# A change to a kernel

A Trainium2 kernel in raw Bass. Each change is traced through the code before it is run; then its result is given, and at the end why.

## The inputs

From the reference program:

~~~python
D_MODEL = 1024
BATCH = 1
SEQ = 512
DEPTH = 1
HEAD_DIM = 128
N_HEADS = D_MODEL // HEAD_DIM
GDN_HEADS = N_HEADS // 2
NSA_HEADS = N_HEADS - GDN_HEADS
GDN_WIDTH = GDN_HEADS * HEAD_DIM
NSA_WIDTH = NSA_HEADS * HEAD_DIM
GDN_CONV = 4
GDN_CHUNK = 64
CMP_BLOCK = 32
CMP_STRIDE = 16
SEL_BLOCK = 64
N_SELECT = 16
WINDOW = 512
Q_BLOCK = 128
D_FF = 2816
FFN_CONV = 3
N_GATES = 3
IN_SPLITS = (GDN_WIDTH, GDN_WIDTH, GDN_WIDTH, GDN_WIDTH, GDN_HEADS, GDN_HEADS,
             NSA_WIDTH, HEAD_DIM, HEAD_DIM, HEAD_DIM, HEAD_DIM, HEAD_DIM, HEAD_DIM,
             N_GATES * NSA_HEADS)
N_IN = 4 * GDN_WIDTH + 2 * GDN_HEADS + NSA_WIDTH + 6 * HEAD_DIM + N_GATES * NSA_HEADS
EPS = 1e-6
NEG_INF = -1e30
FORCE_BONUS = 1e4
CHUNK = 64
N_META = 16
META_PAD = (CHUNK - N_META % CHUNK) % CHUNK
RMS_EPS = 1e-6
GLA_HEADS = 4
GLA_DK = D_MODEL // 8
GLA_DV = D_MODEL // 4
GLA_GATE_RANK = 16
GLA_GATE_NORM = 16.0
GLA_QK = GLA_HEADS * GLA_DK
GLA_VW = GLA_HEADS * GLA_DV
def setup_inputs(seed=0):
    out = dict(first_inputs(seed))
    for name, value in second_inputs(seed + 1).items():
        if name != "x":
            out[name + "_2"] = value
    return out
def setup_inputs(seed=0):
    import zlib
    import numpy as np
    out = dict(_drawn_inputs(seed))
    spreads = {}
    factors = {'norm1_w': 4.274,
     'gdn_out_norm_w': 5.154,
     'nsa_q_norm_w': 8.0,
     'nsa_k_norm_cmp': 29.367,
     'nsa_k_norm_slc': 8.0,
     'nsa_k_norm_win': 8.0,
     'cmp_k_pos': 8.0,
     'cmp_v_pos': 61.259,
     'norm2_w': 3.692,
     'ffn_conv_b': 3.82,
     'gla_b_gate_2': 2.83,
     'gla_norm_w_2': 98.561,
     'ssd_d_2': 200.0,
     'ssd_norm_w_2': 182.304,
     'ln_final_w_2': 22.825,
     'ln_mix_w_2': 3.583,
     'ssd_conv_b_2': 32.753,
     'ln_ffn_w_2': 64.0}
    for name, (base, spread) in spreads.items():
        noise = np.random.default_rng([zlib.crc32(name.encode()), seed]).standard_normal(out[name].shape)
        drawn = base * np.exp(spread * noise) if base else spread * noise
        out[name] = __import__('jax').numpy.asarray(drawn.astype(out[name].dtype))
    for name, factor in factors.items():
        out[name] = (out[name] * factor).astype(out[name].dtype)
    return out
~~~

## The kernel

This version passes the check below. Parts that the changes do not touch are left out, as marked.

~~~python
import concourse.bass as bass
from concourse import mybir
from contextlib import ExitStack
F32 = mybir.dt.float32
R32 = mybir.dt.float32r
U32 = mybir.dt.uint32
ALU = mybir.AluOpType
ACT = mybir.ActivationFunctionType
AX = mybir.AxisListType
M, A_, S_ = ALU.mult, ALU.add, ALU.subtract
NEG = -1e30
EPS = 1e-6
class Mark:
    def __init__(self, name, sem, base):
        self.name, self.sem, self.base = name, sem, base
class Line:
    def __init__(self, e):
        self.e, self.met, self.sent, self.end = e, {}, {}, None
    def wait_ge(self, mark, v):
        v += mark.base
        if v > self.met.get(mark.sem.name, 0):
            self.e.wait_ge(mark.sem, v)
            self.met[mark.sem.name] = v
    def then_inc(self, ins, mark):
        ins.then_inc(mark.sem, 1)
        self.sent[mark.name] = self.sent.get(mark.name, 0) + 1
        self.end = (mark, self.sent[mark.name])
    def settle(self):
        self.wait_ge(*self.end)
CHAINS = [
    [("ada_w", 2), ("w1", 24), ("at_s", 48), ("kV_mm", 3), ("ff", 68), ("qk_mm", 12), ("glo_mm", 2), ("vt_mm", 16),
     ("gk_t", 4), ("up_mm", 8), ("dt_mm", 1), ("x_mm", 48), ("gb_mm", 8), ("usk", 12), ("us", 8), ("w2", 8),
     ("wq_mm", 16), ("sco_mm", 16), ("u_t", 128), ("v_mm", 63), ("vd", 8)],
    [("ada", 22), ("G_mm", 5), ("vm_mm", 4), ("gkd_mm", 4), ("t_mm", 16), ("ijw_mm", 4)],
    [("cmp_h", 4), ("tm_mm", 5), ("g0_mm", 26), ("co_mm", 4), ("gS0_mm", 4), ("dt_c", 2), ("dt_e", 1), ("z_mm", 32),
     ("ab_mm", 112)],
    [("u_mm", 15), ("at_t", 48), ("go_mm", 4), ("gat_mm", 4), ("tM_mm", 4)],
    [("u_all", 15), ("g1_mm", 26), ("wS_mm", 3), ("ga_mm", 16), ("tB_mm", 4)],
    [("me_mm", 1), ("cmp2", 2), ("dc_mm", 2), ("g2_mm", 26), ("go_all", 4), ("gS_mm", 16), ("tBm_mm", 4)],
    [("at_pv", 16), ("go_mm2", 8), ("ss_mm", 32)],
    [("g3_mm", 26), ("gsq_mm", 4), ("cb_mm", 4)],
    [("gall", 4), ("sg_mm", 16)],
    [("scv", 1), ("st_sq", 40)],
    [("hi", 32), ("sco", 16), ("ge_u", 128)],
    [("sc_end", 9), ("wex", 4), ("ph", 64)],
    [("cvs", 12), ("dc_a", 4), ("at_ex", 48), ("c_o", 4), ("fs", 22), ("qk_a", 4), ("vt", 16), ("ga", 16), ("pj_x",
     48), ("gbs", 8), ("mh", 8), ("stg", 112)],
    [("hid", 2), ("me_a", 2), ("g0_sc", 6), ("go_sq", 4), ("fhi", 22), ("gln", 2), ("ge", 8), ("oh", 8), ("dt_x",
     3), ("pj_z", 32)],
    [("me_sq", 1), ("u_sq", 15), ("at_pt", 48), ("go_rt", 4), ("ge_x", 4), ("cv2s", 24)],
    [("u_sr", 5), ("g1_sc", 6), ("go_hi", 4), ("gk_x", 4), ("pj_t", 16)],
    [("w1a", 10), ("g0_ex", 1), ("g2_sc", 6), ("go_c", 8), ("pj_tM", 4)],
# ... lines 53 to 59 stand in the diff
    [("mods", 1), ("nq", 32), ("wdf", 4), ("pl", 64)],
    [("h", 32), ("wsel", 4)],
    [("ve_end", 9), ("ijw", 4)],
    [("w1v", 2), ("blk", 2), ("u_rc", 5), ("at_mx", 48), ("state", 3), ("go_lo", 4), ("fg", 22), ("gcum", 1),
     ("gkn", 4), ("ol", 8), ("cv2", 24), ("ml", 8), ("ab", 112)],
    [("cv", 12), ("tm", 5), ("at_p", 48), ("c_vn", 3), ("flo", 22), ("ge_d", 4), ("dt_av", 1), ("xe", 32)],
    [("u_fin", 15), ("at_lo", 16), ("go_m", 4), ("rd", 16), ("gk_d", 4), ("ss", 32)],
    [("me_v", 2), ("kc", 2), ("me_h", 1), ("g0_dv", 20), ("ge_n", 4), ("pj_cb", 4)],
    [("dc_v", 3), ("g1_dv", 20), ("gk_c", 4), ("xd", 16)],
    [("g0_rd", 1), ("g2_dv", 20), ("gkd", 4), ("yi", 16)],
    [("g1_rd", 1), ("g3_dv", 20), ("gS0", 4), ("yp", 16)],
    [("g2_rd", 1), ("g3_rd", 1), ("gat", 4), ("yv", 16)],
    [("gS", 28), ("mrc", 4)],
    [("grc", 4), ("dgd", 4)],
    [("grs", 4), ("yl", 16)],
]
class Sems:
    def __init__(self, nc, ctx):
        self.made = {}
        for row in CHAINS:
            sem, base = ctx.enter_context(nc.semaphore(row[0][0])), 0
            for name, n in row:
                self.made[name] = Mark(name, sem, base)
                base += n
        self.nc, self.ctx = nc, ctx
    def __call__(self, name):
        if name not in self.made:
            self.made[name] = Mark(name, self.ctx.enter_context(self.nc.semaphore(name)), 0)
        return self.made[name]
def weave(*gens):
    gens = [[g, n, 0.0] for g, n in gens]
    while gens:
        for x in list(gens):
            x[2] += x[1]
            while x[2] >= 1:
                x[2] -= 1
                if next(x[0], 0) == 0:
                    gens.remove(x)
                    break
                yield
def together(*gens):
    for _ in weave(*gens):
        pass
def in_turn(*gens):
    alive = list(gens)
    while alive:
        for x in list(alive):
            if next(x, 0) == 0:
                alive.remove(x)
            yield
def ts(e, out, a, s1, op0, s2=None, op1=None):
    if op1 is None:
        return e.tensor_scalar(out, a, s1, None, op0)
    return e.tensor_scalar(out, a, s1, s2, op0, op1)
def stt(e, out, a, x, b, op0, op1):
    return e.scalar_tensor_tensor(out=out, in0=a, scalar=x, in1=b, op0=op0, op1=op1)
def bc(ap, n):
    a = ap.unsqueeze(2)
    return a.to_broadcast([a.shape[0], a.shape[1], n])
def rep(ap, n):
    a = ap.unsqueeze(1)
    return a.to_broadcast([a.shape[0], n, a.shape[2]])
def flat(ap):
    return ap.rearrange("p a b -> p (a b)")
def quad(ap):
    return ap.rearrange("p (a b) -> p a b", a=4)
CONST = {}
GT = 64
ND = 512 - GT
def const_array():
    import numpy as np
    CONST.clear()
    p = np.arange(128)[:, None]
    i = np.arange(128)[None, :]
    ch = (p // 64) == (i // 64)
    parts = [("ident", p == i), ("ones", np.ones((128, 128))), ("upper", p <= i),
             ("cum64", ch & (p <= i)), ("same64", ch)]
    for l in range(7):
        s = 1 << l
        low, high = (p, i) if l == 0 else (i, p)
# ... lines 140 to 149 left out
    parts.append(("iota", np.broadcast_to(i, (128, 128))))
# ... lines 151 to 214 left out
def _build(nc, D, ctx):
# ... lines 216 to 219 left out
    C = {k: cst[:, o:o + n] for k, (o, n) in CONST.items()}
# ... lines 221 to 239 left out
    ident = C["ident"]
# ... lines 241 to 258 left out
    with ExitStack() as ar:
# ... lines 260 to 280 left out
        with ExitStack() as a2:
# ... lines 282 to 285 left out
            PC = sb("PC", [32, 128], F32, a2)
# ... lines 287 to 375 left out
    with ExitStack() as ar:
        s_ = sb("s_", [128, 16, 128], F32, ar)
        sr = sb("sr", [128, 256], F32, ar)
        top = sb("top", [128, 16, 16], F32, ar)
# ... lines 380 to 383 left out
        paf = sb("paf", [128, 2, 128], F32, ar)
# ... lines 385 to 391 left out
    cand = eq = s_[:, :, :].rearrange("p (h x) k -> p h (x k)", h=8)
    with ExitStack() as ar:
# ... lines 394 to 406 left out
        fin = sb("fin", [128, 8, 512], F32, ar)
# ... lines 408 to 459 left out
    def end_sc(a):
        a.then_inc(a.e.activation(dots[:, 0:1], C["ones"][:, 0:1], ACT.Copy), s("sc_end"))
# ... lines 462 to 466 left out
    def mm(p, out, pairs, start=True, stop=True, check=True):
        for i, (l, r) in enumerate(pairs):
            ins = p.e.matmul(out, l, r, start=start and i == 0, stop=stop and i == len(pairs) - 1,
                             skip_group_check=not check)
        return ins
    def mm3(p, out, pairs, start=True, stop=True, check=True):
        each = []
        for (ah, al), (bh, bl) in pairs:
# ... lines 475 to 515 left out
    def column_sums(p, out, sq, start, stop=True):
        for j in range(4):
            ins = p.e.matmul(out[:, j:j + 1], sq[:, 128 * j:128 * j + 128], C["ones"][:, 0:1], start=start and j == 0,
                             stop=stop, skip_group_check=True)
        return ins
    def on_all_rows(p, out, r):
        for j in range(4):
            ins = p.e.matmul(out[:, 128 * j:128 * j + 128], r[:, j:j + 1].to_broadcast([128, 128]), ident, start=j == 0,
# ... lines 524 to 554 left out
    def norm_table(a):
        a.then_inc(a.e.activation(dots[:, 0:1], C["ones"][:, 0:1], ACT.Sqrt), s("sc"))
# ... lines 557 to 568 left out
    def norm_roots(a, i, src):
# ... lines 570 to 574 left out
        a.then_inc(a.e.activation(dots[:, 0:1], C["ones"][:, 0:1], ACT.Sqrt), s("sc"))
# ... lines 576 to 592 left out
    def norm_ve(v, i, src, wcol, shift=None, out=None):
# ... lines 594 to 603 left out
        for k in range(8):
            if out is not None:
                v.then_inc(stt(v.e, out[:, k, :], src[:, k, :], wcol[:, k:k + 1], bank[6][:, :], M, M), s("fin"))
# ... lines 607 to 632 left out
    def ada_pe(p, i):
        p.wait_ge(s("ada_sum"), ada_at[i])
        for j in range(2):
            c = 2 * i + j
            ins = mm(p, pm[:, c:c + 1], [(mod_acc(i)[:, 128 * j:128 * j + 128], C["ones"][:, 0:1])], check=False)
# ... lines 638 to 696 left out
    def units_pe(p, x):
# ... lines 698 to 700 left out
        for j in range(lo, hi):
# ... lines 702 to 705 left out
            else:
                ins = p.e.matmul(bank[7][0:T, c:c + 1], rs[j % 4][:, 0:T], C["ones"][:, 0:1], start=True, stop=True)
            p.then_inc(ins, s("u_mm"))
    def units_all(p, x):
        lo, hi = UNITS[x]
        p.wait_ge(s("u_sr"), x + 1)
        for j in range(lo, hi):
# ... lines 713 to 717 left out
            else:
                ins = p.e.matmul(bank[4 + j % 3][:, 0:T], ur[0:T, c:c + 1].to_broadcast([T, 128]), ident[0:T, 0:T],
# ... lines 720 to 767 left out
    def blocks_ve(v, c):
# ... lines 769 to 773 left out
        v.then_inc(v.e.tensor_tensor(blk[:, 0:16, :], src[:, :, 0:31], bc(pos[:, 0:16], 31), A_), s("ve"))
        v.then_inc(v.e.tensor_tensor(blk[:, 16:32, :], src[:, :, 1:32], bc(pos[:, 16:32], 31), A_), s("blk"))
# ... lines 776 to 779 left out
    def decay_pe(p):
# ... lines 781 to 783 left out
        p.then_inc(mm(p, bank[3][:, 0:16], [(C["upper"], g16)], check=False), s("dc_mm"))
        p.then_inc(mm(p, bank[3][:, 16:32], [(C["ones"], g16)], check=False), s("dc_mm"))
# ... lines 786 to 803 left out
    def decay_ve(v):
# ... lines 805 to 808 left out
        v.then_inc(v.e.tensor_tensor(u, gA, rep(cc["dtb1"], 4), A_), s("dc_v"))
# ... lines 810 to 813 left out
        v.then_inc(v.e.tensor_tensor(g, u, rep(nA[:, :], 4), M), s("dc_v"))
# ... lines 815 to 825 left out
    def meta_pe(p):
        p.wait_ge(s("me_sq"), 1)
        for k in range(8):
            ins = p.e.matmul(bank[7][:, 64:80], C["ones"], nmt[:, k, :], start=k == 0, stop=k == 7, skip_group_check=True)
# ... lines 830 to 1041 left out
    def lane_pe(p, j):
# ... lines 1043 to 1045 left out
        for i, what in enumerate(LANE):
# ... lines 1047 to 1052 left out
            elif what == "g":
                ins = four(p, ps, lambda h: [(sm["g"][:, j, h:h + 1].to_broadcast([128, 128]), C["upper"])])
            elif what == "beta":
                ins = four(p, ps, lambda h: [(sm["beta"][:, j, h:h + 1].to_broadcast([128, 128]), ident)])
# ... lines 1057 to 1106 left out
    def lane_ve(v, j):
        t, dv = chunk(j), s(f"g{j}_dv")
        ps = quad(bank[j][:, :])
        tt = v.e.tensor_tensor
# ... lines 1111 to 1113 left out
        for i, what in enumerate(LANE):
# ... lines 1115 to 1120 left out
            if what == "beta":
                v.then_inc(tt(AT, ps, Y, M), dv)
                v.then_inc(tt(Y, Y, rep(C["upper"], 4), M), s("ve"))
# ... lines 1124 to 1126 left out
            elif what == "qk":
# ... lines 1128 to 1130 left out
                v.then_inc(tt(XT, AT, rep(C["lvl0"], 4), M), s("ve"))
                v.settle()
                v.then_inc(tt(XT, rep(ident, 4), XT, S_), s(f"g{j}_rd"))
            elif what[0] == "Y":
                v.then_inc(tt(Y, ps, rep(C["lvl" + what[1]], 4), M), dv)
# ... lines 1136 to 1212 left out
        tt = v.e.tensor_tensor
# ... lines 1214 to 1266 left out
    def attn_pe(p):
        for n in range(51):
            if n < 48:
# ... lines 1270 to 1275 left out
                if br == 0:
                    ins = p.e.matmul(ps[:, 0:31], ident, C["cmpadd"][:, 31 * mt:31 * mt + 31], start=False, stop=True,
                                     skip_group_check=True)
                else:
                    ins = p.e.matmul(ps[:, L - 128:L], ident, C["causal"], start=False, stop=True, skip_group_check=True)
# ... lines 1281 to 1293 left out
            if n >= 5 and n % 3 == 2:
# ... lines 1295 to 1302 left out
                pairs = [(vcmp[0:31, :], PC[0:31, 0:128])]
                pairs += [(tm[:, j, 128 * b:128 * b + 128], PT[b][:, 128 * j:128 * j + 128])
                          for b in range(2) for j in range(mt + 1)]
                p.then_inc(mm(p, pm[:, 128:256], pairs, check=False), s("at_pv"))
# ... lines 1307 to 1337 left out
    def attn_ve(v):
# ... lines 1339 to 1343 left out
        for n in range(51):
# ... lines 1345 to 1347 left out
                v.then_inc(v.e.tensor_reduce(s4[:, 0:1], ps[:, 0:span_of(n)], AX.X, ALU.max), s("ve"))
                v.settle()
                v.then_inc(ts(v.e, s4[:, 1:2], s4[:, 0:1], -1e25, ALU.max, -SCL, M), s("at_mx"))
            if 1 <= n < 49:
# ... lines 1352 to 1360 left out
                if br == 0:
                    ins = stt(v.e, P[:, 0:31], P[:, 0:31], s4[:, 3:4], C["cmpmul"][:, 31 * mt:31 * mt + 31], M, M)
# ... lines 1363 to 1592 left out
                v.then_inc(v.e.tensor_copy(km[:, n - 4, :], ps[:, 0:16]), s("ve"))
# ... lines 1594 to 1634 left out
    def logs_ve(v):
# ... lines 1636 to 1643 left out
        for h in range(4):
            v.then_inc(v.e.tensor_tensor_scan(G[:, h, :], C["notfirst"], lt[:, 512 * h:512 * h + 512], 0.0, M, A_),
                       s("ve"))
        for h in range(4):
            ins = v.e.tensor_tensor_scan(Gm[:, h, :], C["ones"][:, 0:16], ltm[:, 16 * h:16 * h + 16], 0.0, M, A_)
# ... lines 1649 to 1665 left out
    def gprep_ve(v, h):
        tt = v.e.tensor_tensor
# ... lines 1668 to 1679 left out
        v.then_inc(v.e.tensor_copy(glg[h % 2][:, :].unsqueeze(2), by8(eG)[:, :, 63:64]), s("ve"))
        v.settle()
        v.then_inc(tt(by8(eN), Gh3[:, :, 63:64].to_broadcast([128, 8, 64]), Gh3, S_), s("ge_d"))
# ... lines 1683 to 1812 left out
    def gscan_ve(v):
# ... lines 1814 to 1820 left out
        for h in range(5):
# ... lines 1822 to 1826 left out
            if here:
                v.wait_ge(s("gkd_mm"), h + 1)
                v.then_inc(ts(v.e, kdt[:, 0, :], bank[2][:, :], C["col01"][:, 0:1], M), s("ve"))
                v.then_inc(ts(v.e, kdt[:, 1, :], bank[2][:, :], C["col01"][:, 1:2], M), s("gkd"))
# ... lines 1831 to 1964 left out
    def project_pe(p, T):
# ... lines 1966 to 1973 left out
        if T == 6:
            p.wait_ge(s("up"), 8)
            p.wait_ge(s("dt_av"), 1)
            p.then_inc(mm(p, bank[3][:, 0:160], [(C["cum64"], flat(av[:, :, :]))], check=False), s("dt_c"))
            p.then_inc(mm(p, bank[3][:, 160:320], [(C["same64"], flat(av[:, :, :]))], start=False, check=False), s("dt_c"))
            p.then_inc(mm(p, bank[5][:, 0:256], [(C["ones"], al2)]), s("dt_e"))
# ... lines 1980 to 2120 left out
    def project_ve(v, T):
        tt = v.e.tensor_tensor
# ... lines 2123 to 2147 left out
        if 20 <= T <= 80 and i == 0:
            v.wait_ge(s("cb_mm"), g)
            v.then_inc(tt(sets[(g - 1) % 2]["cb"][:, :, :], quad(bank[2][:, :]), rep(C["same64"], 4), M), s("pj_cb"))
    def decays_ve(v, T):
        tt = v.e.tensor_tensor
        x = dtx.rearrange("p (a b) -> p a b", a=5)
        a2 = al2.rearrange("p (a b) -> p a b", a=4)
        if T == 1:
# ... lines 2156 to 2159 left out
            v.then_inc(tt(dtt[:, 0:4, :], bank[4][:, 0:128].rearrange("p (a b) -> p a b", a=4), rep(cc["dtb2"], 4), A_),
                       s("ve"))
            v.then_inc(tt(dtt[0:16, 4, :], bank[4][0:16, 128:160], cc["dtb2"][0:16, :], A_), s("dt_v"))
        if T == 4:
# ... lines 2164 to 2167 left out
            v.then_inc(tt(av[:, 0:4, :], dtt[:, 0:4, :], rep(eac[:, 1, :], 4), M), s("ve"))
            v.then_inc(tt(av[0:16, 4, :], dtt[0:16, 4, :], eac[0:16, 1, :], M), s("ve"))
            v.settle()
            v.then_inc(ts(v.e, a2[:, :, 0:32], av[:, 0:4, :], C["col01"][:, 0:1], M), s("ve"))
            v.then_inc(ts(v.e, a2[:, :, 32:64], av[:, 0:4, :], C["col01"][:, 1:2], M), s("dt_av"))
        if T == 7:
            v.wait_ge(s("dt_c"), 2)
            v.then_inc(v.e.tensor_copy(flat(ac[:, :, :]), bank[3][:, 0:160]), s("ve"))
# ... lines 2176 to 2178 left out
        if T == 10:
# ... lines 2180 to 2183 left out
            v.then_inc(ts(v.e, t8[:, :, 0, :], x[:, 0:4, :], C["col01"][:, 0:1], M), s("ve"))
            v.then_inc(ts(v.e, t8[:, :, 1, :], x[:, 0:4, :], C["col01"][:, 1:2], M), s("ve"))
            v.then_inc(v.e.tensor_copy(te[:, 8, :], x[:, 4, :]), s("ve"))
    def scan_pe(p, t, o):
# ... lines 2188 to 2206 left out
        elif o == 0:
# ... lines 2208 to 2213 left out
            for q in range(2):
                for h in range(4):
                    hx = 8 * g + 4 * q + h
                    ins = mm(p, bank[3 + q][:, 128 * h:128 * h + 128],
                             [(av[:, j, hx:hx + 1].to_broadcast([128, 128]), C["cum64"])], start=h == 0, check=False)
# ... lines 2219 to 2281 left out
    def scan_ve(v, t, o):
# ... lines 2283 to 2285 left out
        tt = v.e.tensor_tensor
        def add(c):
# ... lines 2288 to 2291 left out
            v.then_inc(tt(by_h(s1), by_h(s0), bc(eal[:, c, hs], 64), M), s("ve"))
# ... lines 2293 to 2295 left out
        def weigh(c):
            if 8 * g + c >= 1:
                v.wait_ge(s("ss_mm"), 8 * g + c)
            v.then_inc(tt(by_h(xe[(c + 1) % 2][:, :]), by_h(xsg[:, j, :]), bc(te[:, c, hs], 64), M), s("xe"))
        if o == -3 and j == 0:
# ... lines 2301 to 2304 left out
            v.then_inc(tt(by_h(xe[0][0:16, :]), by_h(xsm), bc(te[0:16, 8, hs], 64), M), s("xe"))
# ... lines 2306 to 2317 left out
        elif o == 2:
            v.wait_ge(s("sge"), t + 1)
            v.then_inc(tt(sg[:, :, :], sg[:, :, :], rep(cb[:, j, :], 8), M), s("ve"))
            v.then_inc(tt(by_h(xd[:, :]), by_h(xsg[:, j, :]), bc(dtt[:, j, hs], 64), M), s("xd"))
        elif o == 3:
            v.wait_ge(s("pi_mm"), 8 * g + 2 * j + 2)
            v.then_inc(tt(by_h(yt[:, :]), by_h(bank[6][:, :]), bc(eac[:, j, hs], 64), M), s("yi"))
            if t:
                v.wait_ge(s("msq"), t)
            v.then_inc(tt(by_h(zt[:, :]), by_h(xsg[:, j, :]), bc(cc["dsk"][:, hs], 64), M), s("ve"))
# ... lines 2328 to 2344 left out
        elif o == 7 and j == 3:
# ... lines 2346 to 2348 left out
            v.then_inc(tt(dg[:, :, :], rep(ident, 4), bc(ms[:, 32 + 4 * g:36 + 4 * g], 128), M), s("dgd"))
# ... lines 2350 to 2440 left out
        tt = v.e.tensor_tensor
# ... lines 2442 to 2453 left out
            v.then_inc(tt(m, m, ya2[:, n, :], A_), s("gm"))
            if n:
                lower(n - 1)
            if n == 5:
                next_low(v, "upssd", 6)
        lower(7)
        next_low(v, "upssd", 7)
        v.wait_ge(s("x2"), 16)
        for n in range(8):
            v.wait_ge(s("w2"), n + 1)
            v.then_inc(tt(x2[:, n, :], x2[:, n, :], ob[n][:, :], A_), s("r2"))
            norm_add(v, 3, n - 1)
            if n in (1, 3, 5):
                next_low(v, "wout2", n // 2)
        norm_mean(v, 3)
        next_low(v, "wout2", 3)
        norm_ve(v, 3, x2, cc["lnffn"])
        end_ve(v)
    def score_pe(p):
        run(dense(p, "wq", 0, 16, 2, 8, hk, h_ready(3), lambda n: bank[n % 4][:, :],
                  lambda n: (s("pq"), n - 3) if n >= 4 else None, s("wq_mm"), 0))
        sk = take(p, "subk", 0)[:, 0:2048].rearrange("p (a n) -> p a n", a=16)
        p.wait_ge(s("pq"), 16)
        for j in range(4):
            for q in range(4):
                if j:
                    p.wait_ge(s("sco"), 4 * j + q - 3)
                for x in range(4):
                    n = 4 * q + x
                    ins = mm(p, bank[4 + q][:, 128 * x:128 * x + 128], [(pqT[:, n, 128 * j:128 * j + 128], sk[:, n, :])],
                             start=x == 0, check=False)
                p.then_inc(ins, s("sco_mm"))
        gone("subk", 0, s("sco_mm"), 16)
    def score_sc(a):
        for i in range(8):
            next_high(a, "wq", i)
        arrive(a, 8)
        a.wait_ge(s("xsp"), 32)
        for j in range(4):
            for q in range(4):
                a.wait_ge(s("sco_mm"), 4 * j + q + 1)
                if j >= 2:
                    a.wait_ge(s(f"ssp{j % 2}"), 16)
                a.then_inc(a.e.activation(ssg[j % 2][:, 512 * q:512 * q + 512], bank[4 + q][:, :], ACT.Copy), s("sco"))
        end_sc(a)
    def score_ve(v):
        arrive(v, 8)
        for n in range(16):
            v.wait_ge(s("wq_mm"), n + 1)
            v.then_inc(v.e.tensor_copy(pqT[:, n, :], bank[n % 4][:, :]), s("pq"))
            if n % 2:
                next_low(v, "wq", n // 2)
        end_ve(v)
    def top_idle():
        for _ in range(3 + 8 + 1 + 8 + 1 + 6 + 1):
            yield
    def top_sc(a, j):
        w3 = sel[:, 2, :].rearrange("p (h k) -> p h k", h=8)
        for _ in range(3 + 8 + 1 + 8 + 1 + 6):
            yield
        a.wait_ge(s("wdf"), j + 1)
        a.then_inc(a.e.activation(w3, w3, ACT.Exp), s("wex"))
        yield
    def top_ve(v, j):
        tt = v.e.tensor_tensor
        def top16(vals, idx, src, scratch):
            v.settle()
            v.then_inc(v.e.max(vals[:, 0:8], src), s("ve"))
            v.settle()
            v.then_inc(v.e.max_index(idx[:, 0:8], vals[:, 0:8], src), s("ve"))
            v.then_inc(v.e.match_replace(scratch, vals[:, 0:8], src, -3e38), s("ve"))
            v.settle()
            v.then_inc(v.e.max(vals[:, 8:16], scratch), s("ve"))
            v.settle()
            v.then_inc(v.e.max_index(idx[:, 8:16], vals[:, 8:16], scratch), s("ve"))
        for _ in range(3):
            yield
        v.wait_ge(s("sload"), 16 * (j + 1))
        for n in range(16):
            top16(top[:, n, :], tix[:, n, :], s_[:, n, :], sr[:, 0:128])
# ... lines 2534 to 2542 stand in the diff
        for h in range(8):
            top16(best[:, h, :], pix[:, h, :], cand[:, h, :], sr[:, :])
            yield
        for x, (op, by) in enumerate(((ALU.logical_shift_right, 4), (ALU.bitwise_and, 15))):
            v.settle()
            v.then_inc(ts(v.e, pa[:, :, :], pix[:, :, :], by, op), s("ve"))
            v.settle()
            v.then_inc(v.e.tensor_copy(paf[:, x, :], flat(pa[:, :, :])), s("ve"))
# ... lines 2551 to 2565 stand in the diff
            v.settle()
            v.then_inc(v.e.tensor_reduce(sel[:, c, :], eq[:, :, :].rearrange("p h (k a) -> p (h k) a", a=16), AX.X, A_),
                       s("seld"))
            yield
        w3 = sel[:, 2, :].rearrange("p (h k) -> p h k", h=8)
        v.then_inc(tt(w3, best[:, :, :], best[:, :, 0:1].to_broadcast([128, 8, 16]), S_), s("wdf"))
        v.wait_ge(s("wex"), j + 1)
        v.then_inc(v.e.tensor_reduce(red8[:, 0, :], w3, AX.X, A_), s("ve"))
        v.settle()
        v.then_inc(v.e.reciprocal(red8[:, 1, :], red8[:, 0, :]), s("ve"))
        v.settle()
        v.then_inc(tt(w3, w3, bc(red8[:, 1, :], 16), M), s("wsel"))
        if j == 0:
            v.then_inc(stt(v.e, gsel[0:GT, 0, :], sel[0:GT, 0, :], 128.0, sel[0:GT, 1, :], M, A_), s("gsel"))
            v.wait_ge(s("wsel"), 1)
            v.then_inc(v.e.tensor_copy(gsel[0:GT, 1, :].bitcast(F32), sel[0:GT, 2, :]), s("gsel"))
        yield
    def top_sy(y, j):
        if j:
            y.wait_ge(s("seld"), 2 * j)
        else:
            arrive(y, 9)
            y.wait_ge(s("ssp0"), 32)
            y.wait_ge(s("ssp1"), 32)
        y.e.dma_start(s_[:, :, :], sd_[j].rearrange("p (a b) -> p a b", a=16)).then_inc(s("sload").sem, 16)
        yield from top_idle()
    def quads(j):
        return [(32 * j + q - 16, q) for q in range(16 if j == 0 else 0, 32)]
    WST = 256, 192
    def hot_pe(p, j):
        yield
        yield
        p.wait_ge(s("wsel"), j + 1)
        if j:
            p.wait_ge(s("ijw"), j)
        for c in range(3):
            ins = tr(p, bank[4][:, 128 * c:128 * c + 128], sel[:, c, :])
        p.then_inc(ins, s("ijw_mm"))
        yield
        yield
        yield
        for t, q in quads(j):
            if t >= 3:
                p.wait_ge(s("stg"), t - 2)
            p.wait_ge(s("ab"), t + 1)
            for z in range(4):
                ins = mm(p, bank[5 + t % 3][:, 128 * z:128 * z + 128], [(Ah[t % 3][:, z, :], Bh[t % 3][:, z, :])],
                         start=z == 0, check=False)
            p.then_inc(ins, s("ab_mm"))
            yield
        yield
    def hot_sc(a, j):
        for _ in range(5):
            yield
        for t, q in quads(j):
            b, place = t // 16, stage[t // 16 % 2]
            if b >= 2:
                a.wait_ge(s(f"wst{b % 2}"), 64 * (b // 2))
            a.wait_ge(s("ab_mm"), t + 1)
            a.then_inc(a.e.activation(place[:, :, 4 * (q % 16):4 * (q % 16) + 4].rearrange("p j t -> p t j"),
                                      quad(bank[5 + t % 3][:, :]), ACT.Copy), s("stg"))
            yield
        yield
    def hot_ve(v, j):
        for _ in range(3):
            yield
        v.wait_ge(s("ijw_mm"), j + 1)
        if j:
            v.wait_ge(s("ab"), 32 * j - 16)
        v.then_inc(v.e.tensor_copy(flat(ijw[:, :, :]), bank[4][:, 0:384]), s("ijw"))
        v.settle()
        for t, q in quads(j):
            if t >= 3:
                v.wait_ge(s("ab_mm"), t - 2)
            v.e.tensor_tensor(Bh[t % 3][:, :, :], rep(C["iota"], 4), bc(ijw[:, 1, 4 * q:4 * q + 4], 128), ALU.is_equal)
            for z in range(4):
                k = 4 * q + z
                ins = v.e.tensor_scalar(Ah[t % 3][:, z, :], C["iota"], ijw[:, 0, k:k + 1], ijw[:, 2, k:k + 1],
                                        ALU.is_equal, M)
            v.then_inc(ins, s("ab"))
# ... lines 2646 to 2661 left out
    def choose(top, hot, start):
        yield from top(0)
        for j in range(3):
            yield from weave((hot(j), 1), (top(j + 1), 0.75))
# ... lines 2666 to 2873 left out
    def v_ve(v):
# ... lines 2875 to 2888 left out
        norm_ve(v, 4, x3, cc["lnfin"], out=fin)
    def v_sy(y):
# ... lines 2891 to 2896 left out
        for d in range(8):
            y.wait_ge(s("fin"), d + 1)
            y.e.dma_start(D["out"][:, d, :], fin[:, d, :]).then_inc(s("out").sem, 16)
# ... lines 2900 to 3139 left out
~~~

## The check

Each version is built for the chip and then run in the instruction-level simulator with its race detector on. The run must end, and the outputs must be finite and agree with the reference within bounds. A version can fail by a data race, a semaphore race, a deadlock, NaN or inf, wrong values, a read of memory that it has not written, or a refusal by the build. The simulator fills memory that was never written with NaN and refuses most reads of bytes that still belong to an earlier tile. The race detector takes semaphore waits and drains, with what follows from them, as order. Queue order serves between TensorE's matmuls and transposes, except in the row-tile case below; on another engine it does not order a compute instruction's write after an earlier compute instruction's read, whatever the distance. It also counts as data races, when nothing orders them, two engines on one PSUM bank and 32-partition quadrant, reads included; two matmuls from different row tiles of one tiling mode into one bank and quadrant; and two Pool instructions in which different Q7 cores both read or both write the same 16 partitions, the cores being counted from each operand's start partition. A wait on an engine's compute instruction covers its earlier compute instructions. Most reads of SBUF or PSUM bytes last written under another tensor's name are refused, padding included.

## Change 1, to the kernel above

~~~diff
--- before.py
+++ after.py
@@ -53,7 +53,7 @@
     [("at_hi", 16), ("gsq", 8), ("pj_tB", 4)],
     [("g1_ex", 1), ("g3_sc", 6), ("grt", 4), ("pj_tBm", 4)],
     [("g2_ex", 1), ("g3_ex", 1), ("sga", 16)],
-    [("ve", 1356), ("fin", 8)],
+    [("ve", 1216), ("fin", 8)],
     [("ada_sum", 22), ("go_rc", 4), ("r1", 8), ("fc", 44), ("qk_v", 8), ("glo", 2), ("G", 5), ("vm", 4), ("gk_m",
      4), ("om", 8), ("up", 8), ("raw0", 2), ("dt_v", 2), ("ctm", 8), ("gm", 8), ("r2", 8), ("pq", 16), ("seld", 8),
      ("gw", 64), ("fr", 8)],
@@ -2534,9 +2534,10 @@
             if n % 2:
                 yield
         v.settle()
-        for h in range(8):
-            v.then_inc(tt(cand[:, h, :].rearrange("p (a b) -> p a b", a=16), bc(top[:, 2 * h, :], 16),
-                          rep(top[:, 2 * h + 1, :], 16), A_), s("ve"))
+        pairs = top[:, :, :].rearrange("p (h c) k -> p h c k", c=2)
+        v.then_inc(tt(cand[:, :, :].rearrange("p h (a b) -> p h a b", a=16),
+                      pairs[:, :, 0, :].unsqueeze(3).to_broadcast([128, 8, 16, 16]),
+                      pairs[:, :, 1, :].unsqueeze(2).to_broadcast([128, 8, 16, 16]), A_), s("ve"))
         v.settle()
         v.then_inc(v.e.tensor_copy(top[:, :, :], tix[:, :, :]), s("ve"))
         yield
@@ -2551,15 +2552,12 @@
         yield
         for c in range(2):
             v.settle()
-            for h in range(8):
-                e3 = eq[:, h, :].rearrange("p (k a) -> p k a", k=16)
-                v.then_inc(tt(e3, bc(paf[:, c, 16 * h:16 * h + 16], 16), rep(C["iota"][:, 0:16], 16), ALU.is_equal),
-                           s("ve"))
+            places = eq[:, :, :].rearrange("p h (k a) -> p (h k) a", a=16)
+            v.then_inc(tt(places, bc(paf[:, c, :], 16), rep(C["iota"][:, 0:16], 128), ALU.is_equal), s("ve"))
             yield
             v.settle()
-            for h in range(8):
-                e3 = eq[:, h, :].rearrange("p (k a) -> p k a", k=16)
-                v.then_inc(tt(e3, e3, rep(top[:, 2 * h + c, :], 16), M), s("ve"))
+            e4 = eq[:, :, :].rearrange("p h (k a) -> p h k a", k=16)
+            v.then_inc(tt(e4, e4, pairs[:, :, c, :].unsqueeze(2).to_broadcast([128, 8, 16, 16]), M), s("ve"))
             yield
             if j and c == 0:
                 v.wait_ge(s("ijw_mm"), j)
~~~

### Trace

1. Hunks in order.
 - CHAINS: `("ve", 1356)` becomes `("ve", 1216)`; it shares its semaphore with `fin`, whose base it sets.
 - Candidate sums: eight adds into `cand[:, h, :]` become one; `pairs`, a four-dim view of `top`, is introduced. Buffers `top` and `s_` (through `cand`); one `ve` increment instead of eight.
 - Comparison: eight `is_equal` ops into `eq` become one over `places`, reading `paf` and `C["iota"]`.
 - Product: eight in-place multiplies become one over `e4`, reading `top` through `pairs[:, :, c, :]`.
 No PSUM bank, DMA or yield changes.

2. The constant. Does 1216 equal the new number of `ve` increments? `choose` runs `yield from top(0)` and then `top(j + 1)` for j = 0, 1, 2, so `top_ve` runs with j = 0, 1, 2, 3. Per trip the candidate add goes from 8 to 1 (7 fewer). For each of two values of c, the comparison drops 7 and the product drops 7: 28 fewer. That is 35 per trip and 140 over four trips. 1356 − 140 = 1216, which agrees with the new row. `fin` is then waited as `v += mark.base`, 1216 + d + 1, with increments by the same engine following the 1216th `ve`. With a base too high the store would hang, and with one too low it would read early; neither holds.

3. Relative waits on `ve`. `settle` uses `self.end = (mark, self.sent[mark.name])`, a count kept by the builder, so it follows the smaller number by itself. `met` also compares totals that include the base: `ve` has base 0 as first in its row. Nothing printed waits on `ve` with a literal from another engine.

4. Candidate sums, shapes. `top` is `[128, 16, 16]`; `"p (h c) k -> p h c k", c=2` gives `[128, 8, 2, 16]` with h stepping 32 elements, c stepping 16, k stepping 1. `pairs[:, :, 0, :]` is `[128, 8, 16]`; `unsqueeze(3)` makes `[128, 8, 16, 1]`, broadcast to `[128, 8, 16, 16]`: free pairs [32, 8], [1, 16], [0, 16]. The second operand starts 16 elements later: [32, 8], [0, 16], [1, 16]. The output `cand` is `[128, 8, 256]`, split to `[128, 8, 16, 16]`, contiguous.
 Values: old h = 0 wrote element (a, b) as `top[:, 0, a] + top[:, 1, b]`. New h = 0 reads offsets a and 16 + b, the same. At h = 4 the offsets are 128 + a and 144 + b, rows 8 and 9, as `2 * h` and `2 * h + 1`. At h = 7 they are 224 + a and 240 + b; the last is 255, inside the 256 elements of a row of `top`.

5. Legality of a three-free-dim operand. Does `tensor_tensor` accept it? The Trainium skill, on DVE scalar operands, gives the tensor-tensor layout as three 3-D patterns; on SBUF, it says that partitions come from dim 0 with a separate channel count, the step/count pairs describing the element dims. Partition plus three free dims therefore fits exactly for both inputs, even where nothing merges. The output merges further or stays at three. The inputs' steps are small (32 at most), and dim 0 is the ordinary partition step, over 128 rows. Both inputs start at partition 0, so the two-quadrant hang condition does not arise. Step 0 appears only on inputs; no output names an element twice.

6. Ordering around the candidate sums. `cand` is the bytes of `s_`, read by the preceding `top16` calls (`max`, `max_index`, `match_replace`). Could the larger write meet one of those reads? `v.settle()` stands directly before; it waits on the last `ve` of `top16`, which covers earlier instructions of that engine. The same settle orders the `max` writes of `top` before the new read. Afterwards `v.settle()` precedes `tensor_copy(top[:, :, :], tix[:, :, :])`, so the overwrite of `top` comes after the add has read it, and the later `top16` on `cand` begins with its own settle.

7. Lifetime of `pairs`. It is a view made before `top` is overwritten with indices. Should the product see scores or indices? The old product read `top[:, 2 * h + c, :]` after that copy, therefore indices. A view is an address, so the new read at run time also takes the indices. The copy is settled by the first line of the next `top16`. The name `pairs` is local to `top_ve`; the lists called `pairs` elsewhere belong to other functions.

8. Comparison. `eq` is `[128, 8, 256]`; `"p h (k a) -> p (h k) a", a=16` gives `[128, 128, 16]`, h stepping 256 = 16 × 16, so the merge is regular; the reduction already printed uses this view. `bc(paf[:, c, :], 16)` takes `paf[:, c, :]` of `[128, 128]` to `[128, 128, 16]`. `rep(C["iota"][:, 0:16], 128)` is `[128, 128, 16]`, free steps 0 and 1.
 Row h × 16 + k: for h = 0, k = 0 it reads `paf` 0; for h = 3, k = 5, row 53, against the old slice `16 * h : 16 * h + 16` at 48 + 5; for h = 7, k = 15, row 127. All 128 were written by `tensor_copy(paf[:, x, :], flat(pa[:, :, :]))`, for x = 0 and 1, before the loop. Iota columns 0 to 15 are loaded constants.
 Ordering: `v.settle()` opens each c, so the `paf` writes and, for c = 0, the reads of `cand` are complete; for c = 1 the previous reduction, whose end is a `seld` count, is what settle waits for. The overwrite of `eq` at c = 1 is thus after the reduction's read.

9. Product. `e4` is `[128, 8, 16, 16]`; the operand `pairs[:, :, c, :].unsqueeze(2)` is `[128, 8, 1, 16]`, broadcast over k: element (h, k, a) gets `top[:, 2 * h + c, a]`, exactly the old `rep`. With c = 1, h = 7 the start is 240 and the last element 255. Does writing over `in0` spoil it? Each output element sits at its own input's address, in the same traversal order, and the Trainium skill's two-port split, which makes overlaps unsafe, is not available to a two-tensor op. `v.settle()` before it orders the comparison's write; the settle before the reduction orders the product.

10. Neighbours on other engines. For j = 1 the DMA into `s_` waits `y.wait_ge(s("seld"), 2 * j)`, and `seld` still gets one per c, after the product. The load for j therefore follows the last read of `eq` in the trip before. The wait `ijw_mm` on j at c = 0 is untouched, guarding `sel` writes against the transposes. No wait was removed with the old loops; they held none.

11. Interleaving. `top_idle` and `top_sc` count 3 + 8 + 1 + 8 + 1 + 6 turns and then one more. The changed part still has one yield after the index copy, and three for each c, since the old inner loops held no yield. The weave keeps the same order of hot and top instructions on the engine, so no cycle is newly formed.

12. Weighing. The increment total, the three index maps, the ordering and the operand ranks all close. The riskiest new access is the full `pairs` broadcast with three free dims, which fits the three-dim operand layout, its read of `top` being closed by the `v.settle()` before it. The forecast is a pass; what risk remains lies in the builder's acceptance of the four-dim views.

Verdict before the run: it passes the check (chance of passing: 92 in 100).

### Result

The version passed the check. It also gave the right result on a Trainium2 chip.

## Why change 1 passed

A near version deadlocked:

~~~text
DeadlockException: Deadlock detected!
simulate(): machine quiescent with 5 timeline(s) still parked — deadlock:
  Core 0: SP is stuck at I-28298 (DMACopy, kernel.py:2897): ve (Sem120) is 1224 and must be >= 1357. Everything found on this core that adds to it has run; DVE I-26994 (TensorScalarPtr, kernel.py:115) is the last in program order.
  Core 0: DVE is stuck at I-28324 (EventSemaphore, just after kernel.py:115): barrier_Pool_Activation_PE_DVE_SP_release (Sem97) is 0 and must be >= 1. PL I-28329 (EventSemaphore) would add 4, but comes 1 instruction after I-28328, where PL is stuck.
[cut]
~~~

From that version to this one:

~~~diff
--- before.py
+++ after.py
@@ -54,5 +54,5 @@
     [("g1_ex", 1), ("g3_sc", 6), ("grt", 4), ("pj_tBm", 4)],
     [("g2_ex", 1), ("g3_ex", 1), ("sga", 16)],
-    [("ve", 1356), ("fin", 8)],
+    [("ve", 1216), ("fin", 8)],
     [("ada_sum", 22), ("go_rc", 4), ("r1", 8), ("fc", 44), ("qk_v", 8), ("glo", 2), ("G", 5), ("vm", 4), ("gk_m",
      4), ("om", 8), ("up", 8), ("raw0", 2), ("dt_v", 2), ("ctm", 8), ("gm", 8), ("r2", 8), ("pq", 16), ("seld", 8),
~~~

The easiest place to break is the count in `CHAINS`. `fin` shares the semaphore of `ve`, and its base is the number in `("ve", 1216)`. `Line.wait_ge` adds that base to every wait, so the number must equal the `ve` increments really issued.

Each `top_ve` trip loses 7 increments at the candidate sums and 28 in the two passes over `c`: 35. Four trips lose 140, and 1356 − 140 = 1216.

The near version kept `("ve", 1356)`. In `v_sy`, `y.wait_ge(s("fin"), d + 1)` at d = 0 then asks for 1357. The message shows SP stuck with `ve` at 1224, which is 1216 plus the 8 `fin` increments, and says everything that adds to it has run. DVE's barrier wait follows from that stall.

The merged arithmetic keeps its indices: `pairs[:, :, c, :]` reaches rows 2h + c of `top`, and `places` lists h × 16 + k as `paf` does. The `v.settle()` calls before the sums, comparison and product order each larger read and write. The deciding rule comes from the code; the message confirms it.

The trace in hindsight. The forecast was right. Step 2 decided it, with 35 per trip, 140 in all and 1216 left; the near run's 1224 confirms that total.

Two steps name the settled mark too narrowly. Step 6 says "it waits on the last `ve` of `top16`", and step 8 says the reduction "is what settle waits for". A `yield` precedes both settles, so where the woven `hot_ve` resumes there, `end` can be its later `ab` mark. The wait still covers the earlier instructions of that engine, so the order claimed holds.

The pass settles the doubt in step 12 about the builder accepting the four-dim views. Step 2 could not see every left-out `ve` increment; it took the old constant as exact.

To carry over. When operations that each increment a semaphore are merged, recount the increments over all trips and correct every base on that chained semaphore, because later waits are offset by it.
